# A change to a kernel

A Trainium2 kernel in raw Bass. Each change is traced through the code before it is run; then its result is given, and at the end why.

## The inputs

From the reference program:

~~~python
D_MODEL = 1024
BATCH = 1
SEQ = 512
DEPTH = 2
A_GROUPS = 8
A_GROUP_DIM = 64
A_WIDTH = A_GROUPS * A_GROUP_DIM
A_CHUNK = 128
B_HEADS = 8
B_HEAD_DIM = 64
B_WIDTH = B_HEADS * B_HEAD_DIM
B_BRANCHES = ((128, 1), (512, 4), (2048, 16))
B_BLOCK = 128
C_HEADS = 4
C_DK = 128
C_DV = 256
C_GATE_RANK = 16
C_TAU = 16.0
C_CHUNK = 64
D_FF = 2816
CONV_W = 3
EPS = 1e-6
NEG = -1e30
N_EVEN = (DEPTH + 1) // 2
N_ODD = DEPTH // 2
EVEN_IN = 2 * A_WIDTH + 3 * B_WIDTH
ODD_IN = 2 * C_HEADS * C_DK + 2 * C_HEADS * C_DV + C_GATE_RANK
N_HEADS_ATTN = 8
HEAD_DIM = 64
N_KV_GROUPS = 2
HEADS_PER_GROUP = N_HEADS_ATTN // N_KV_GROUPS
D_ATTN = N_HEADS_ATTN * HEAD_DIM
D_KV = N_KV_GROUPS * HEAD_DIM
D_CONV = D_MODEL - D_ATTN
CONV_WIDTH = 3
CMP_BLOCK = 32
CMP_STRIDE = 16
CMP_OVERLAP = CMP_BLOCK // CMP_STRIDE
CMP_HIDDEN = 256
SEL_BLOCK = 64
SEL_RATIO = SEL_BLOCK // CMP_STRIDE
N_SELECT = 16
WINDOW = 512
Q_BLOCK = 128
ROPE_THETA = 500000.0
ROPE_DIM = HEAD_DIM // 4
NEG_INF = -1e30
def setup_inputs(seed=0):
    out = dict(first_inputs(seed))
    for name, value in second_inputs(seed + 1).items():
        if name != "x":
            out[name + "_2"] = value
    return out
def setup_inputs(seed=0):
    import zlib
    import numpy as np
    out = dict(_drawn_inputs(seed))
    spreads = {}
    factors = {'ev_a_ln_b': 8.0,
     'ev_q_g': 5.195,
     'ev_k_g': 4.489,
     'ffn_conv_b': 4.357,
     'cmp_pe_k_2': 8.0,
     'cmp_pe_v_2': 2.941,
     'ffn2_norm_post_2': 2.714}
    for name, (base, spread) in spreads.items():
        noise = np.random.default_rng([zlib.crc32(name.encode()), seed]).standard_normal(out[name].shape)
        drawn = base * np.exp(spread * noise) if base else spread * noise
        out[name] = __import__('jax').numpy.asarray(drawn.astype(out[name].dtype))
    for name, factor in factors.items():
        out[name] = (out[name] * factor).astype(out[name].dtype)
    return out
~~~

## The kernel

This version passes the check below. Parts that the changes do not touch are left out, as marked.

~~~python
from contextlib import ExitStack
import numpy as np
import concourse.bass as bass
from concourse import mybir
F32 = mybir.dt.float32
F32R = mybir.dt.float32r
I32 = mybir.dt.int32
ALU = mybir.AluOpType
ACT = mybir.ActivationFunctionType
AX = mybir.AxisListType
P = 128
T = 512
# ... lines 13 to 22 left out
RING = 4
AHEAD = 2
# ... lines 25 to 47 left out
class Count:
# ... lines 49 to 53 left out
    def __call__(self, sem, k=1):
# ... lines 55 to 57 left out
    def skip(self, sem, k=1):
        self.n[id(sem)] = self.n.get(id(sem), 0) + k
    def loop(self, eng, trips, body):
        before, marks = dict(self.n), (self.chunk, self.group)
        body(Nowhere(), 0)
        per = {k: v - before.get(k, 0) for k, v in self.n.items() if v != before.get(k, 0)}
        moved = (self.chunk - marks[0], self.group - marks[1])
        self.n, (self.chunk, self.group) = dict(before), marks
        with eng.Fori(0, trips, 1) as i:
            self.per, self.i = per, i
            body(eng, i)
        self.per, self.i = {}, None
        self.n = {**before, **{k: before.get(k, 0) + trips * v for k, v in per.items()}}
        self.chunk, self.group = marks[0] + trips * moved[0], marks[1] + trips * moved[1]
# ... lines 72 to 83 left out
class Core:
    def __init__(self, nc, ctx):
# ... lines 86 to 101 left out
        self.stage, o = at("stage", [RING, CHUNK], RAW)
        self.w_lo, _ = at("w_lo", [RING, KT, CW], RAW, F32R)
        self.w_hi, o = at("w_hi", [RING, KT, CW], o, F32R)
# ... lines 105 to 111 left out
        self.gate, o = at("gate", [2, T + 2], o)
# ... lines 113 to 132 left out
        self.ev_p = [at(f"ev_p{i}", [2, T], o)[0] for i, o in enumerate((M2, M2 + 4096, M2 + 10240))]
# ... lines 134 to 160 left out
        self.b_den, _ = at("b_den", [4, 4], M1 + 24064)
# ... lines 162 to 169 left out
        self.b_pT, _ = at("b_pT", [2, 2, T], M2 + 12288)
# ... lines 171 to 193 left out
        def sem(name):
            return ctx.enter_context(nc.semaphore(name))
# ... lines 196 to 259 left out
        self.o_ready = sem("o_ready")
        self.reset_loaded = sem("reset_loaded")
        self.od_mask_loaded = sem("od_mask_loaded")
        self.wa_loaded = sem("wa_loaded")
        self.silu_ready = sem("silu_ready")
        self.abs_ready = sem("abs_ready")
        self.ln_ready = sem("ln_ready")
        self.decay_ready = sem("decay_ready")
        self.left_ready = sem("left_ready")
        self.od_exp = sem("od_exp")
        self.o_copied = sem("o_copied")
        self.od_chain = sem("od_chain")
        self.nsa_free = sem("nsa_free")
        self.pos_loaded = sem("pos_loaded")
        self.b_masks_loaded = sem("b_masks_loaded")
        self.w2_loaded = sem("w2_loaded")
        self.angle_ready = sem("angle_ready")
        self.trig_ready = sem("trig_ready")
        self.kc_taken = sem("kc_taken")
        self.pairs_loaded = sem("pairs_loaded")
        self.gates_turned = sem("gates_turned")
        self.gates_taken = sem("gates_taken")
        self.a_ready = sem("a_ready")
        self.a_hi_done = sem("a_hi_done")
        self.a_lo_done = sem("a_lo_done")
        self.cmp_taken = sem("cmp_taken")
        self.cmp_gelu = sem("cmp_gelu")
        self.cmp_turned = sem("cmp_turned")
        self.cmp_hT = sem("cmp_hT")
        self.cmp_out = sem("cmp_out")
        self.cmp_copied = sem("cmp_copied")
        self.kv_taken = sem("kv_taken")
        self.rope_ps = sem("rope_ps")
        self.rope_read = sem("rope_read")
        self.q_taken = sem("q_taken")
        self.half_sq = sem("half_sq")
        self.half_ssq = sem("half_ssq")
        self.half_std = sem("half_std")
        self.half_done = sem("half_done")
        self.conv_done = sem("conv_done")
        self.nsa_step = sem("nsa_step")
        self.masks_turned = sem("masks_turned")
        self.half_spread = sem("half_spread")
        self.half_rstd = sem("half_rstd")
        self.a_cmp_norm = sem("a_cmp_norm")
# ... lines 305 to 310 stand in the diff
        self.a_prob = sem("a_prob")
        self.a_probT = sem("a_probT")
        self.a_pv = sem("a_pv")
        self.a_cmp_sub = sem("a_cmp_sub")
        self.a_cmp_exp = sem("a_cmp_exp")
        self.a_gate_exp = sem("a_gate_exp")
        self.a_val = sem("a_val")
        self.spread_ready = sem("spread_ready")
        self.rstd_copied = sem("rstd_copied")
        self.bank0_done = sem("bank0_done")
        self.p_sqa = sem("p_sqa")
        self.p_sqb = sem("p_sqb")
        self.p_yg = sem("p_yg")
        self.p_add = sem("p_add")
        self.p_total = sem("p_total")
        self.zeros_ready = sem("zeros_ready")
        self.turn_loaded = sem("turn_loaded")
        self.gate_ready = sem("gate_ready")
        self.conv_tap = sem("conv_tap")
        self.conv_sum = sem("conv_sum")
        self.act_ready = sem("act_ready")
        self.val_ready = sem("val_ready")
        self.hid_hi_done = sem("hid_hi_done")
        self.hid_lo_done = sem("hid_lo_done")
        self.w_loaded = [ctx.enter_context(nc.semaphore(f"w_loaded{i}")) for i in range(RING)]
def carry(e, c, scalar=False, turn=0):
    if scalar:
        e.activation(c.stat[:, 13:14], c.eps, ACT.Copy)
    else:
        e.memset(c.stat[:, 24 + turn:25 + turn], 0.0)
def chunk_products(pe, n, c, acc, hi, lo, nk, k0=0, start=True, stop=True, wait_k=None, mt=2, at={}):
    s = n.chunk % RING
    if n.chunk > 0:
        pe.wait_ge(c.w_lo_done, n(c.w_lo_done))
    for k in range(nk):
        if n.chunk == 0 and k % 2 == 0:
            pe.wait_ge(c.part_lo, k // 2 + 1)
        if k in at:
            at[k]()
        if wait_k is not None:
            pe.wait_ge(wait_k, n(wait_k))
        for m in range(mt):
            w = (c.w_hi[:, s, k, m * P:(m + 1) * P], c.w_lo[:, s, k, m * P:(m + 1) * P])
            r = (hi[:, k0 + k, :], lo[:, k0 + k, :])
            for j, (a, b) in enumerate(((1, 0), (0, 1), (0, 0))):
# ... lines 356 to 359 left out
def token_products(pe, n, c, acc, at={}):
    s = n.chunk % RING
    pe.wait_ge(c.w_lo_done, n(c.w_lo_done))
    for k in range(KT):
        if k in at:
            at[k]()
        for t in range(TT):
            out = acc[:, t // 2, t % 2 * CW:(t % 2 + 1) * CW]
            r = slice(t * P, (t + 1) * P)
            for j, (x, w) in enumerate(((c.h_hi, c.w_lo), (c.h_lo, c.w_hi), (c.h_hi, c.w_hi))):
# ... lines 370 to 394 left out
        last = pe.matmul(bank[:, i:i + 1], src[:, i * P:(i + 1) * P], ones[:, 0:1],
                         start=start and i == 0, stop=stop and i == TT - 1)
# ... lines 397 to 403 left out
        last = pe.matmul(bank[:, i * P:(i + 1) * P], cols[:, i:i + 1].to_broadcast([P, P]), c.ident[:, :],
                         start=True, stop=True)
# ... lines 406 to 411 left out
def first_pair(pe, n, c, accs):
    slots = [n.chunk % RING, (n.chunk + 1) % RING]
# ... lines 414 to 431 left out
def first_chunk(pe, n, c, acc):
    s = n.chunk % RING
# ... lines 434 to 446 left out
def chunk_halves(pe, n, c, acc, hi, lo, nk, k0, start, mid):
    s = n.chunk % RING
    pe.wait_ge(c.w_lo_done, n(c.w_lo_done))
    for m in range(2):
        for k in range(nk):
# ... lines 452 to 455 left out
            for j, (a, b) in enumerate(((1, 0), (0, 1), (0, 0))):
# ... lines 457 to 472 left out
def ffn_in_tensor(pe, n, c):
# ... lines 474 to 479 left out
    n.loop(pe, 4, lambda e, i: (pair(e, 2 * i), pair(e, 2 * i + 1)))
    pair(pe, FPAIRS - 1)
def ffn_down_tensor(pe, n, c, post):
    c.result_slot[post] = n.slot()
    for g in range(4):
        acc = group_slot(pe, n, c)
        for j, nk in enumerate(DOWN_K):
# ... lines 487 to 502 left out
def split_next(act, n, c):
    s = n.chunk % RING
    act.wait_ge(c.w_loaded[s], n(c.w_loaded[s], 16))
    act.activation(c.w_hi[:, s, :, :].rearrange("p k n -> p (k n)"), c.stage[:, s, :], ACT.Copy)\
# ... lines 507 to 511 left out
def norm_copy(act, n, c):
# ... lines 513 to 515 left out
    act.activation(c.rstd[:, :], c.m[1][:, :], ACT.Copy).then_inc(c.rstd_copied, 1)
def next_h_scalar(act, n, c, m, ready, norm):
    if ready is not None:
        act.wait_ge(ready, n(ready))
    for j in range(2):
        col = PC["norm"] + norm * 8
        act.activation(tile(c.h_hi, 2 * m + j), tile(c.x, 2 * m + j), ACT.Copy,
# ... lines 523 to 526 left out
def ffn_in_scalar(act, n, c, conv):
    def pair(e, i, last=False):
        e.wait_ge(c.gate_ready, n(c.gate_ready))
        if conv is not None:
            for j in range(2):
                f = 2 * i + j
                col = PC["fcw"] + conv * FT * 3
                e.activation(c.sq[:, j, :], c.gate[:, j, 0:T], ACT.Identity,
# ... lines 535 to 538 left out
        else:
            e.activation(c.sq[:, :, :], c.gate[:, :, 2:], ACT.Silu).then_inc(c.act_ready, 1)
# ... lines 541 to 544 left out
        e.activation(two(c.hid_hi, i), c.val[:, :, :], ACT.Copy).then_inc(c.hid_hi_done, 1)
# ... lines 546 to 550 left out
    n.loop(act, (FPAIRS - 1) // 2, lambda e, i: (pair(e, 2 * i), pair(e, 2 * i + 1)))
    pair(act, FPAIRS - 1, True)
def result_scalar(act, n, c, chunks, norm, post):
# ... lines 554 to 559 left out
    for m in range(4):
# ... lines 561 to 563 left out
        if m < 3:
            act.wait_ge(c.chunk_done, n.chunk - AHEAD)
# ... lines 566 to 571 left out
        else:
# ... lines 573 to 576 left out
            act.wait_ge(c.chunk_done, n.chunk - AHEAD)
# ... lines 578 to 583 left out
    for k in range(KT):
        act.wait_ge(c.x_ready, n(c.x_ready))
        col = PC["norm"] + norm * 8 + k
        act.activation(c.h_hi[:, k, :], c.x[:, k, :], ACT.Copy, scale=c.par[:, col:col + 1])\
# ... lines 588 to 628 left out
def ffn_in_vector(dve, n, c, conv):
    rstd = over_tiles(c.rstd[:, :])
    def pair(e, i, extra=False):
        e.wait_ge(c.chunk_done, n(c.chunk_done))
        e.tensor_tensor(c.gate[:, :, 2:], c.ps[n.slot()][:, :, :], rstd, ALU.mult)\
# ... lines 634 to 636 left out
        if conv is not None:
            e.memset(c.gate[:, :, 0:2], 0.0).then_inc(c.gate_ready, 1)
            for j in range(2):
                e.wait_ge(c.conv_tap, n(c.conv_tap))
                for k in (1, 2):
# ... lines 642 to 644 left out
                    e.scalar_tensor_tensor(c.sq[:, j, :], c.gate[:, j, k:k + T],
# ... lines 646 to 648 left out
        else:
            e.memset(c.gate[:, :, 0:2], 0.0).then_inc(c.gate_ready, 1)
# ... lines 651 to 665 left out
    n.loop(dve, FPAIRS - 1, lambda e, i: pair(e, i + 1))
# ... lines 667 to 748 left out
def even_tensor(pe, n, c, norm):
# ... lines 750 to 752 left out
    def z(**kw):
        chunk_products(pe, n, c, group_slot(pe, n, c), c.h_hi, c.h_lo, KT, **kw)
# ... lines 755 to 790 left out
        for hh in range(2):
# ... lines 792 to 797 left out
        for hh in range(2):
# ... lines 799 to 845 left out
def even_scalar(act, n, c, norm, a, out):
# ... lines 847 to 881 left out
    def high(m):
        act.wait_ge(c.mixed, n(c.mixed))
        act.activation(c.hid_hi[:, m, :], c.ev_u[:, m, :], ACT.Copy).then_inc(c.hid_hi_done, 1)
    def exps(s):
        m, i = EV_STEPS[s]
        for hh in range(2):
# ... lines 888 to 892 left out
    def copies(s):
        m, i = EV_STEPS[s]
        for hh in range(2):
            act.wait_ge(c.probT_ready, 2 * s + hh + 1)
            act.activation(c.ev_pT[:, s % 2, hh, 0:(i + 1) * P], c.m[hh][:, 0:(i + 1) * P], ACT.Copy)\
# ... lines 898 to 922 left out
    for s in range(2, EV_N + 5):
        if s >= 4 and s - 4 < EV_N and ev_ends(s - 4):
            m = EV_STEPS[s - 4][0]
            act.wait_ge(c.pair_ready, m + 1)
            act.activation(c.hid_hi[:, 4 + m, :], c.m[2 + m % 2][:, :], ACT.Copy).then_inc(c.hid_hi_done, 1)
# ... lines 928 to 1003 left out
        for hh in range(2):
# ... lines 1005 to 1014 left out
        for hh in range(2):
# ... lines 1016 to 1068 left out
def odd_tensor(pe, n, c, norm):
# ... lines 1070 to 1127 left out
    def z(**kw):
        chunk_products(pe, n, c, group_slot(pe, n, c), c.h_hi, c.h_lo, KT, **kw)
# ... lines 1130 to 1146 left out
def odd_scalar(act, n, c, norm, a, out):
# ... lines 1148 to 1164 left out
    def keys(h):
        act.wait_ge(c.ks_turned, n(c.ks_turned))
        act.activation(c.od_kstoks[:, h, :], c.m[3][:, :], ACT.Copy).then_inc(c.kstok_ready, 1)
# ... lines 1168 to 1174 left out
    def gate(h):
# ... lines 1176 to 1178 left out
    def high(h):
        act.wait_ge(c.mixed, n(c.mixed))
        act.activation(c.hid_hi[:, 2 * h:2 * h + 2, :], head_out(c, h)[:, :, :], ACT.Copy).then_inc(c.hid_hi_done, 1)
# ... lines 1182 to 1205 left out
    gate(0)
# ... lines 1207 to 1212 left out
    gate(1)
# ... lines 1214 to 1219 left out
    gate(2)
# ... lines 1221 to 1224 left out
    gate(3)
# ... lines 1226 to 1375 left out
def nsa_steps():
    return ([(i, m, (br,)) for i in (3, 2) for m in range(4) for br in range(2)]
            + [(i, m, (0, 1)) for i in (1, 0) for m in range(4)])
STEPS = nsa_steps()
N_STEPS = len(STEPS)
EXPS = [2 * len(brs) for _, _, brs in STEPS]
def exps_until(s):
    return sum(EXPS[:s])
def group_starts(s):
    return s == 0 or STEPS[s][0] != STEPS[s - 1][0]
def group_ends(s):
    return s == N_STEPS - 1 or STEPS[s][0] != STEPS[s + 1][0]
def score_view(c, l, s):
    return c.mp[1] if s == 0 else c.ps[(s - 1 + c.score_slot[l]) % 2]
def step_prob(c, s, hh, r):
    i, _, brs = STEPS[s]
    w = (i + 1) * P
    return c.b_p[:, s % 3, hh, r * w:(r + 1) * w]
def nsa_tensor(pe, n, c, l, norm, post):
    def z(**kw):
        chunk_products(pe, n, c, group_slot(pe, n, c), c.h_hi, c.h_lo, KT, **kw)
    def compressed(kv):
        acc = group_slot(pe, n, c)
        pe.wait_ge(c.a_lo_done, n(c.a_lo_done))
        for half in range(2):
            s = n.chunk % RING
            pe.wait_ge(c.w_lo_done, n(c.w_lo_done))
            for k in range(KT):
# ... lines 1404 to 1406 left out
                for q, (a, b) in enumerate(((1, 0), (0, 1), (0, 0))):
# ... lines 1408 to 1421 left out
                last = pe.matmul(c.m[3][:, 0:BOTH], c.b_w2k[:, k, :], c.b_hT[:, k, :, 0, 0:N_CMP],
                                 start=k == 0, stop=k == 1)
        else:
            for g in range(2):
                for k in range(2):
                    last = pe.matmul(c.m[3][:, g * HD:(g + 1) * HD], c.b_hT[:, k, g, :, :], c.b_w2v[:, k, :],
                                     start=k == 0, stop=k == 1)
        last.then_inc(c.cmp_out, 1)
    def turn_k():
        pe.wait_ge(c.kv_taken, n(c.kv_taken))
        pe.matmul(c.m[1][:, :], c.b_turn[:, :], c.b_kv[:, 0, :], start=True, stop=True)\
            .then_inc(c.rope_ps, 1)
    def turn_v():
        for t in range(TT):
            last = pe.transpose(c.m[3][:, t * P:(t + 1) * P], c.b_kv[:, 1, t * P:(t + 1) * P], c.ident[:, :])
        last.then_inc(c.tok_ready, 1)
    def turn_q(j):
        pe.wait_ge(c.q_taken, n(c.q_taken))
        for k in range(2):
            last = pe.matmul(c.m[1 - j + k][:, :], c.b_turn[:, :], c.b_q[:, 2 * j + k, :], start=True, stop=True)
        last.then_inc(c.rope_ps, 1)
    def rope_was_read():
        pe.wait_ge(c.rope_read, n(c.rope_read))
    def gates_turn():
        pe.wait_ge(c.gates_taken, n(c.gates_taken))
        for t in range(TT):
            last = pe.transpose(c.m[1][:, t * 24:(t + 1) * 24], c.acc[0:24, 0, t * P:(t + 1) * P],
                                c.ident[0:24, 0:24])
        last.then_inc(c.gates_turned, 1)
    def scores(s):
        i, m, brs = STEPS[s]
        w = (i + 1) * P
        bank = score_view(c, l, s)
        if s < 3:
            pe.wait_ge(c.group_taken, n.group - (s < 2))
        else:
            pe.wait_ge(c.a_max, 64 * l + exps_until(s - 1))
        for r, br in enumerate(brs):
            for hh in range(2):
                rows = slice(HD * hh, HD * hh + HD)
                last = pe.matmul(bank[:, hh, r * w:(r + 1) * w], c.b_qr[rows, m, i * P:(i + 1) * P],
                                 c.b_k[rows, br, 0:w], start=True, stop=True)
        last.then_inc(c.a_score, 1)
    def turn(s):
# ... lines 1466 to 1479 stand in the diff
                for hh in range(2):
                    last = pe.matmul(c.m[2 + i % 2][HD * hh:HD * hh + HD, m * P:(m + 1) * P],
                                     c.b_va[:, br, j, hh, :], c.b_pT[:, s % 2, hh, t * P:(t + 1) * P],
                                     start=False, stop=group_ends(s) and r == len(brs) - 1 and j == i)
        if group_ends(s):
            last.then_inc(c.a_pv, 1)
    def compressed_scores():
        pe.wait_ge(c.cmp_copied, 2 * l + 1)
        pe.wait_ge(c.masks_turned, 2 * (l + 1))
        for i in range(TT):
            for m in range(4):
                for hh in range(2):
                    rows = slice(HD * hh, HD * hh + HD)
                    pe.matmul(c.mp[1][:, hh, i * P + m * 32:i * P + (m + 1) * 32],
                              c.b_q[rows, m, i * P:(i + 1) * P], c.b_kc[rows, :],
                              start=i == 0 and m == 0, stop=False)
        for hh in range(2):
            last = pe.matmul(c.mp[1][:, hh, :], c.b_identr[:, :],
                             c.b_cmask[:, :, :, :].rearrange("p i m k -> p (i m k)"), start=False, stop=True)
        last.then_inc(c.a_score, 1)
    def compressed_prob_turn():
        pe.wait_ge(c.a_cmp_norm, l + 1)
        for hh in range(2):
            for i in range(TT):
                last = pe.transpose(c.m[hh][:, i * P:(i + 1) * P], c.b_p[:, 2, hh, i * P:(i + 1) * P],
                                    c.ident[:, :])
# ... lines 1506 to 1512 stand in the diff
            pe.wait_ge(c.a_oT, 4 * l + 2 - i)
        for m in range(4):
            for hh in range(2):
                pe.matmul(c.m[2 + i % 2][HD * hh:HD * hh + HD, m * P:(m + 1) * P], c.b_vbd[:, hh, m, :],
                          c.b_pcT[:, hh, i * P:(i + 1) * P], start=m == 0, stop=False)
    def half_sums():
        pe.wait_ge(c.a_sum, 5 * l + 1)
        token_sums(pe, c.m[2], c.ones, c.acc[:, 0, :], True, True).then_inc(c.half_ssq, 1)
    def half_spread():
        pe.wait_ge(c.half_rstd, n(c.half_rstd))
        spread_columns(pe, c, c.m[2], c.col[:, 0:4]).then_inc(c.half_spread, 1)
    first_pair(pe, n, c, [group_slot(pe, n, c), extra_slot(n, c)])
    chunk_products(pe, n, c, slot_after_extra(pe, n, c), c.h_hi, c.h_lo, KT, at={1: lambda: spread(pe, n, c)})
    chunk_products(pe, n, c, slot_after_extra(pe, n, c), c.h_hi, c.h_lo, KT)
    pe.wait_ge(c.turn_loaded, 16 * (l + 1))
    turn_k()
    turn_v()
    compressed(0)
    z()
    pe.wait_ge(c.tok_copied, n(c.tok_copied))
    compressed_turn(0)
    compressed(1)
    rope_was_read()
    turn_q(0)
    compressed_out(0)
    z()
    pe.wait_ge(c.cmp_copied, n(c.cmp_copied))
    compressed_turn(1)
    z(mt=1)
    compressed_out(1)
    rope_was_read()
    turn_k()
    pe.wait_ge(c.cmp_copied, n(c.cmp_copied))
    turn_v()
    z()
    rope_was_read()
    gates_turn()
    z()
    pe.wait_ge(c.a_gate_exp, l + 1)
    turn_q(1)
    pe.wait_ge(c.tok_copied, n(c.tok_copied))
    compressed_scores()
    z()
    rope_was_read()
# ... lines 1557 to 1560 left out
    for s in range(2, N_STEPS + 3):
        if s < N_STEPS:
# ... lines 1563 to 1567 left out
        if 2 <= s < N_STEPS + 2:
            turn(s - 2)
        if s >= 3:
            if group_starts(s - 3):
                compressed_values(STEPS[s - 3][0])
            values(s - 3)
    def half(acc, s, k0, start, stop, at={}):
        for k in range(k0, k0 + 4):
            if k in at:
                at[k]()
            for m in range(2):
                w = (c.w_hi[:, s, k, m * P:(m + 1) * P], c.w_lo[:, s, k, m * P:(m + 1) * P])
                r = (c.hid_hi[:, k, :], c.hid_lo[:, k, :])
                for j, (a, b) in enumerate(((1, 0), (0, 1), (0, 0))):
# ... lines 1582 to 1591 left out
    slots = [n.chunk % RING, (n.chunk + 1) % RING]
# ... lines 1593 to 1598 left out
    first = n(c.hid_lo_done, 4) - 4
    tile_done = {k: (lambda k=k: pe.wait_ge(c.hid_lo_done, first + k + 1)) for k in range(4)}
# ... lines 1601 to 1606 left out
def nsa_scalar(act, n, c, l, norm, post, a, out):
# ... lines 1608 to 1614 left out
    act.activation(c.rstd[:, :], c.m[1][:, :], ACT.Copy).then_inc(c.rstd_copied, 1)
# ... lines 1616 to 1627 left out
    act.activation(c.b_identr[:, :], c.ident[:, :], ACT.Copy).then_inc(c.masks_turned, 1)
    act.activation(c.b_cmask[:, :, :, :], c.b_cmask0[:, :, :, :], ACT.Copy)\
        .then_inc(c.masks_turned, 1)
    def token_values(b):
        act.wait_ge(c.tok_ready, n(c.tok_ready))
        act.activation(c.b_va[:, b, :, :, :], c.m[3][:, :].rearrange("p (t g d) -> p t g d", t=TT, g=2),
                       ACT.Copy).then_inc(c.tok_copied, 1)
    def rounded(kv):
        act.wait_ge(c.a_ready, n(c.a_ready, 2))
        act.activation(c.b_a_hi[:, kv, 0:16 * BOTH], c.b_flat[:, 0:16 * BOTH], ACT.Copy)\
# ... lines 1638 to 1641 left out
    def turned_h():
        act.wait_ge(c.cmp_turned, n(c.cmp_turned))
        for k in range(2):
            last = act.activation(
                c.b_hT[:, k, :, :, 0:N_CMP],
                c.m[3][:, k * BOTH:(k + 1) * BOTH].rearrange("p (g n) -> p g n", g=2).unsqueeze(2)
                .to_broadcast([P, 2, 4, N_CMP]), ACT.Copy)
# ... lines 1649 to 1664 left out
    split_next(act, n, c)
    act.wait_ge(c.zeros_ready, l + 1)
    turned_h()
    act.wait_ge(c.cmp_out, n(c.cmp_out))
    for g in range(2):
        r = slice(HD * g, HD * g + HD)
        last = act.activation(c.b_kc[r, 0:N_CMP], c.m[3][r, g * N_CMP:(g + 1) * N_CMP], ACT.Copy)
    last.then_inc(c.cmp_copied, 1)
    gelu(1)
    split_next(act, n, c)
    split_next(act, n, c)
    turned_h()
    split_next(act, n, c)
    act.wait_ge(c.cmp_out, n(c.cmp_out))
    for m in range(4):
        r = slice(32 * m, 32 * m + 32)
        last = act.activation(c.b_vbd[r, :, m, :], c.m[3][r, 0:P].rearrange("p (g d) -> p g d", g=2), ACT.Copy)
    last.then_inc(c.cmp_copied, 1)
    token_values(1)
    split_next(act, n, c)
    act.wait_ge(c.gates_turned, n(c.gates_turned))
    act.activation(c.b_g[:, :, :].rearrange("p t h -> p (t h)"), c.m[1][:, 0:TT * 24], ACT.Exp, scale=-1.0)\
        .then_inc(c.a_gate_exp, 1)
    split_next(act, n, c)
    act.wait_ge(c.a_cmp_sub, l + 1)
    act.dma_start(c.b_amask[:, :], a["b_amask"]).then_inc(c.b_masks_loaded, 16)
    act.activation(c.b_p[:, 2, :, :], c.b_p[:, 2, :, :], ACT.Exp).then_inc(c.a_cmp_exp, 1)
    split_next(act, n, c)
    for hh in range(2):
        act.wait_ge(c.a_probT, 50 * l + hh + 1)
        act.activation(c.b_pcT[:, hh, :], c.m[hh][:, :], ACT.Copy).then_inc(c.a_copied, 1)
    split_next(act, n, c)
    groups = 0
    half_done = n(c.half_done, 2)
    for s in range(N_STEPS + 4):
        if s >= 4 and group_ends(s - 4):
            i = STEPS[s - 4][0]
            bank = c.m[2 + i % 2][:, :].rearrange("p (m q) -> p m q", m=4)
            act.wait_ge(c.a_pv, 4 * l + groups + 1)
            act.activation(c.b_oT[:, :, i * P:(i + 1) * P], bank, ACT.Copy)
            if groups >= 1:
                act.wait_ge(c.a_sum, 5 * l + 1 + groups)
            act.activation(c.sq[:, 0, :].rearrange("p (m q) -> p m q", m=4), bank, ACT.Square).then_inc(c.a_oT, 1)
            groups += 1
# ... lines 1709 to 1717 stand in the diff
            for hh in range(2):
                for r, br in enumerate(brs):
                    u = 2 * hh + br
                    act.wait_ge(c.a_max, 64 * l + exps_until(s) + hh * len(brs) + r + 1)
                    act.activation(step_prob(c, s, hh, r), step_prob(c, s, hh, r), ACT.Exp, scale=-1.0,
                                   bias=c.b_nmax[:, s % 4, u:u + 1],
                                   accum_out=c.b_den[:, s % 4, u:u + 1]).then_inc(c.a_prob, 1)
        if s == 3:
            act.wait_ge(c.conv_done, n(c.conv_done))
            for j in range(2):
                act.activation((c.sq, c.val)[j][:, :, :], c.b_y[:, 2 * j:2 * j + 2, :], ACT.Square)\
                    .then_inc(c.half_sq, 1)
        if s == 6:
            act.wait_ge(c.half_ssq, n(c.half_ssq))
            act.activation(c.col[:, 0:4], c.m[2][:, 0:4], ACT.Sqrt, bias=c.eps, scale=1.0 / 512)\
                .then_inc(c.half_std, 1)
        if 11 <= s < 15:
            if s == 11:
                act.wait_ge(c.half_done, half_done)
            col = PC["con"] + 4 * l + s - 11
            act.activation(c.hid_hi[:, s - 7, :], c.b_y[:, s - 11, :], ACT.Copy, scale=c.par[:, col:col + 1])\
                .then_inc(c.hid_hi_done, 1)
        if s == N_STEPS:
            act.activation(c.col[:, 4:5], c.eps, ACT.Sqrt)
    act.wait_ge(c.half_ssq, n(c.half_ssq))
    act.activation(c.col[:, 0:4], c.m[0][:, 0:4], ACT.Sqrt, bias=c.eps, scale=1.0 / 512).then_inc(c.half_std, 1)
    for m in range(4):
        act.wait_ge(c.a_val, 4 * l + m + 1)
        act.activation(c.hid_hi[:, m, :], c.b_oT[:, m, :], ACT.Copy).then_inc(c.hid_hi_done, 1)
    n.skip(c.group_taken, 14)
    result_scalar(act, n, c, 1, norm, post)
def nsa_vector(dve, n, c, l, norm, post):
    def take(dst, scale=1.0, extra=False):
        dve.wait_ge(c.chunk_done, n(c.chunk_done))
        dve.scalar_tensor_tensor(dst, (c.mp[1] if extra else c.ps[n.slot()])[:, :, :], scale, over_tiles(c.rstd[:, :]),
                                 ALU.mult, ALU.mult).then_inc(c.group_taken, 1)
        n.group += 1
        n.flip += extra
        dve.wait_ge(c.group_taken, n(c.group_taken))
    def signal(sem):
        dve.memset(c.stat[:, 8:9], 0.0).then_inc(sem, 1)
    def step(ins):
        ins.then_inc(c.nsa_step, 1)
        dve.wait_ge(c.nsa_step, n(c.nsa_step))
    def angle(t, quarter):
        turns = c.gate[:, 0, 0:T]
        step(dve.tensor_scalar(turns, c.b_ang[:, :], float(1 / (2 * np.pi)), quarter, ALU.mult, ALU.add))
        step(dve.tensor_scalar(turns, turns, ROUND, None, ALU.add))
        step(dve.tensor_scalar(turns, turns, ROUND, None, ALU.subtract))
        step(dve.scalar_tensor_tensor(t[:, :], turns, -TWO_PI[0], c.b_ang[:, :], ALU.mult, ALU.add))
        step(dve.scalar_tensor_tensor(t[:, :], turns, -TWO_PI[1], t[:, :], ALU.mult, ALU.add))
        step(dve.scalar_tensor_tensor(t[:, :], turns, -TWO_PI[2], t[:, :], ALU.mult, ALU.add))
        step(dve.tensor_scalar(t[:, :], t[:, :], float(2 * np.pi * quarter), 3.1415925, ALU.add, ALU.min))
        dve.tensor_scalar(t[:, :], t[:, :], -3.1415925, None, ALU.max).then_inc(c.angle_ready, 1)
    def rope_k(b):
# ... lines 1773 to 1777 left out
        step(dve.tensor_tensor(k, k, c.b_ang[:, :], ALU.add))
    def rope_q(j):
# ... lines 1780 to 1788 left out
        step(dve.tensor_tensor(q, q, c.val[:, :, :], ALU.add))
# ... lines 1790 to 1808 left out
    def conv(j):
        u = c.b_u[j]
        step(dve.tensor_tensor(u[:, :, :], u[:, :, :], c.val[:, :, :], ALU.mult))
        for m in (2 * j, 2 * j + 1):
            w = [c.par[:, PC["cw"] + 12 * l + 4 * k + m:][:, 0:1] for k in range(3)]
            step(dve.tensor_scalar(c.b_y[:, m, :], u[:, m % 2, :], w[2], None, ALU.mult))
            for k, s in ((1, 1), (0, 2)):
                step(dve.scalar_tensor_tensor(c.b_y[:, m, s:], u[:, m % 2, 0:T - s], w[k],
# ... lines 1817 to 1824 left out
    def gated(j):
        y = c.b_y[:, 2 * j:2 * j + 2, :]
        step(dve.tensor_tensor(y, y, c.val[:, :, :], ALU.mult))
# ... lines 1828 to 1835 left out
    step(dve.tensor_copy(c.b_ang[:, :], c.b_pos[:, :]))
    step(dve.tensor_scalar(c.b_ang[:, :], c.b_ang[:, :], c.par[:, PC["freq"]:PC["freq"] + 1], None,
# ... lines 1838 to 1850 left out
    take(c.b_q[:, 0:2, :], HD ** -0.5)
    signal(c.q_taken)
    hidden(1)
    rope_q(0)
    take(c.b_kv[:, :, :])
    signal(c.kv_taken)
    dve.wait_ge(c.chunk_done, n(c.chunk_done))
    dve.tensor_tensor(c.acc[0:24, 0, :], c.ps[n.slot()][0:24, 0, :], c.rstd[0:24, :], ALU.mult)\
        .then_inc(c.group_taken, 1)
    n.group += 1
    dve.wait_ge(c.group_taken, n(c.group_taken))
    signal(c.gates_taken)
    rope_k(1)
    take(c.b_q[:, 2:4, :], HD ** -0.5)
    signal(c.q_taken)
    dve.wait_ge(c.a_gate_exp, l + 1)
    g = c.b_g[:, :, :].rearrange("p t h -> p (t h)")
    step(dve.tensor_scalar(g, g, 1.0, None, ALU.add))
    step(dve.reciprocal(g, g))
    step(dve.tensor_scalar(c.b_g[:, 0, 0:8], c.b_g[:, 0, 0:8], c.b_valid[:, 0:1], None, ALU.mult))
    take(c.b_u[1][:, :, :])
    rope_q(1)
    cells = c.mp[1][:, :, :].rearrange("p b (r k) -> p (b r) k", k=32)
    prob = c.b_p[:, 2, :, :].rearrange("p b (r k) -> p (b r) k", k=32)
    cst = c.b_cst[:, :, :].rearrange("p b r -> p (b r)")
    dve.wait_ge(c.a_score, 25 * l + 1)
    step(dve.tensor_reduce(cst, cells, AX.X, ALU.max, negate=True))
    dve.tensor_tensor(prob, cells, cst.unsqueeze(2).to_broadcast([P, 32, 32]), ALU.add)\
        .then_inc(c.a_cmp_sub, 1)
    dve.wait_ge(c.a_cmp_exp, l + 1)
    step(dve.tensor_reduce(cst, prob, AX.X, ALU.add))
    step(dve.reciprocal(cst, cst))
    rows = c.b_cst[:, :, :].rearrange("p h (i m) -> p h i m", i=TT)
    step(dve.tensor_tensor(rows, rows, c.b_g[:, :, 0:8].rearrange("p i (h m) -> p h i m", h=2), ALU.mult))
    dve.tensor_tensor(prob, prob, cst.unsqueeze(2).to_broadcast([P, 32, 32]), ALU.mult)\
        .then_inc(c.a_cmp_norm, 1)
    take(c.val[:, :, :])
    conv(1)
    take(c.val[:, :, :])
    gated(0)
    def shares(s):
        i, m, brs = STEPS[s]
        w = (i + 1) * P
        dve.wait_ge(c.a_prob, 64 * l + exps_until(s + 1))
# ... lines 1895 to 1907 stand in the diff
        dve.wait_ge(c.a_oT, 4 * l + g + 1)
        dve.tensor_reduce(c.acc[:, 1, i * P:(i + 1) * P], c.sq[:, 0, :].rearrange("p (m q) -> p q m", m=4), AX.X,
                          ALU.add).then_inc(c.a_sum, 1)
    for s in range(N_STEPS + 5):
        if s == 2:
            take(c.val[:, :, :])
            gated(1)
            signal(c.conv_done)
        if s < N_STEPS:
            i, _, brs = STEPS[s]
            w = (i + 1) * P
            dve.wait_ge(c.a_score, 25 * l + s + 2)
            if s == 0:
                dve.wait_ge(c.b_masks_loaded, 48 * (l + 1))
            if s >= 2:
                dve.wait_ge(c.a_probT, 50 * l + 2 * s - 2)
            for hh in range(2):
                for r, br in enumerate(brs):
                    dve.tensor_tensor_reduce(step_prob(c, s, hh, r), score_view(c, l, s)[:, hh, r * w:(r + 1) * w],
                                             c.b_amask[:, T - w:T], -1.0, 3e38, ALU.add, ALU.min,
# ... lines 1928 to 1933 stand in the diff
            dve.tensor_tensor(c.acc[:, 0, :], c.sq[:, 0, :], c.sq[:, 1, :], ALU.add).then_inc(c.a_sum, 1)
        if s >= 5 and s - 5 < N_STEPS and group_ends(s - 5):
            group_sums(s - 5)
        if s == 7:
            dve.wait_ge(c.half_std, n(c.half_std))
            dve.reciprocal(c.col[:, 0:4], c.col[:, 0:4]).then_inc(c.half_rstd, 1)
        if 9 <= s < 11:
            if s == 9:
                dve.wait_ge(c.half_spread, n(c.half_spread))
            x = c.b_y[:, 2 * s - 18:2 * s - 16, :]
            dve.tensor_tensor(x, x, over_tiles(c.m[2][:, :]), ALU.mult).then_inc(c.half_done, 1)
        if s == 11:
            dve.wait_ge(c.half_done, n(c.half_done, 2))
        if 12 <= s < 16:
            m = s - 12
            col = PC["con"] + 4 * l + m
            dve.wait_ge(c.hid_hi_done, n(c.hid_hi_done))
            dve.scalar_tensor_tensor(c.hid_lo[:, 4 + m, :], c.b_y[:, m, :], c.par[:, col:col + 1],
                                     c.hid_hi[:, 4 + m, :].bitcast(F32), ALU.mult, ALU.subtract)\
                .then_inc(c.hid_lo_done, 1)
    dve.wait_ge(c.half_std, n(c.half_std))
    dve.reciprocal(c.col[:, 0:4], c.col[:, 0:4]).then_inc(c.half_rstd, 1)
    dve.wait_ge(c.half_spread, n(c.half_spread))
    for m in range(TT + 1):
        if m < TT:
            col = PC["aon"] + 4 * l + m
            dve.scalar_tensor_tensor(c.b_oT[:, m, :], c.b_oT[:, m, :], c.par[:, col:col + 1], c.m[1][:, :],
                                     ALU.mult, ALU.mult).then_inc(c.a_val, 1)
        if m >= 1:
            dve.wait_ge(c.a_val, 4 * l + m)
            dve.wait_ge(c.hid_hi_done, n(c.hid_hi_done))
# ... lines 1965 to 1970 stand in the diff
        c = Core(nc, ctx)
        block = ctx.enter_context(nc.Block())
        def each_chunk(eng, n, body):
            for s in range(RING):
                body(eng, s, s, True)
            rounds = n_chunks // RING
            n.loop(eng, rounds - 1, lambda e, i: [body(e, RING * (i + 1) + s, s, False) for s in range(RING)])
            for s in range(n_chunks % RING):
                body(eng, rounds * RING + s, s, False)
        @block.sync
        def _(sp):
            n = Count()
            sp.dma_start(c.par[:, :], a["par"]).then_inc(c.params_loaded, 16)
            first = a["w"][0:1, :, :].rearrange("o p n -> (o p) n")
            for p in range(PARTS):
                sp.dma_start(two(c.x, p), a["xT"][:, 2 * p:2 * p + 2, :]).then_inc(c.x_part[p], 16)
                sp.dma_start(c.stage[:, 0, p * PART:(p + 1) * PART], first[:, p * PART:(p + 1) * PART])\
                    .then_inc(c.w_part[p], 16)
            def load(e, chunk, s, first):
                if first and s == 0:
                    return
                if not first:
                    e.wait_ge(c.chunk_done, n(c.chunk_done))
                e.dma_start(c.stage[:, s, :], a["w"][bass.ds(chunk, 1), :, :]
                            .rearrange("o p n -> (o p) n")).then_inc(c.w_loaded[s], 16)
            each_chunk(sp, n, load)
        @block.gpsimd
        def _(pool):
            n = Count()
            def low_part(e, chunk, s, first):
                if first and s == 0:
                    for p in range(PARTS):
                        e.wait_ge(c.part_hi, p + 1)
                        k = slice(2 * p, 2 * p + 2)
                        e.tensor_tensor(c.w_lo[:, 0, k, :].rearrange("p k n -> p (k n)"),
                                        c.stage[:, 0, p * PART:(p + 1) * PART],
                                        c.w_hi[:, 0, k, :].rearrange("p k n -> p (k n)").bitcast(F32),
                                        ALU.subtract).then_inc(c.part_lo, 1)
                    return
                e.wait_ge(c.w_hi_done, n(c.w_hi_done))
                for k in range(0, KT, 2):
                    last = e.tensor_tensor(c.w_lo[:, s, k:k + 2, :].rearrange("p k n -> p (k n)"),
                                           c.stage[:, s, k * CW:(k + 2) * CW],
# ... lines 2014 to 2020 stand in the diff
            for kind, kw in plan:
                TENSOR[kind](pe, n, c, **kw)
        @block.scalar
        def _(act):
            n = Count()
            act.dma_start(c.ident[:, :], a["ident"]).then_inc(c.ident_loaded, 16)
            act.dma_start(c.blockones[:, :], a["blockones"]).then_inc(c.blockones_loaded, 16)
            act.dma_start(c.ones[:, :], a["ones"]).then_inc(c.ones_loaded, 16)
            act.wait_ge(c.params_loaded, 16)
            for kind, kw in plan:
                SCALAR[kind](act, n, c, a=a, out=out, **kw)
        @block.vector
        def _(dve):
            n = Count()
            dve.wait_ge(c.params_loaded, 16)
            for l in range(2):
                for f in (0, 2):
                    at = PC["post"] + 8 * (3 * l + f)
                    dve.tensor_scalar(c.par[:, at:at + 8], c.par[:, at:at + 8], 0.5, None, ALU.mult)
            dve.memset(c.eps, EPS).then_inc(c.eps_ready, 1)
            for kind, kw in plan:
                VECTOR[kind](dve, n, c, **kw)
def first_scalar(act, n, c, norm, a, out):
    for p in range(PARTS):
        act.wait_ge(c.w_part[p], 16)
        act.activation(c.w_hi[:, 0, 2 * p:2 * p + 2, :].rearrange("p k n -> p (k n)"),
                       c.stage[:, 0, p * PART:(p + 1) * PART], ACT.Copy).then_inc(c.part_hi, 1)
        act.wait_ge(c.x_part[p], 16)
        for k in (2 * p, 2 * p + 1):
            col = PC["norm"] + norm * 8 + k
            act.activation(c.h_hi[:, k, :], c.x[:, k, :], ACT.Copy, scale=c.par[:, col:col + 1])\
                .then_inc(c.h_hi_done, 1)
    n.chunk += 1
    act.wait_ge(c.eps_ready, 1)
    split_next(act, n, c)
    for m, t in enumerate((c.acc, c.sq, c.val, c.sq)):
        if m == 3:
            act.wait_ge(c.acc_ready, n(c.acc_ready, 2))
        act.activation(t[:, :, :], two(c.x, m), ACT.Square).then_inc(c.sq_ready, 1)
    n.skip(c.acc_ready, 2)
def first_vector(dve, n, c, norm):
    for k in range(KT):
        col = PC["norm"] + norm * 8 + k
        dve.wait_ge(c.h_hi_done, n(c.h_hi_done))
# ... lines 2065 to 2089 left out
TENSOR = {"nsa": nsa_tensor, "odd": odd_tensor, "even": even_tensor, "first": nothing, "free": nothing, "ffn": ffn_tensor, "last": nothing}
SCALAR = {"free": nothing, "nsa": nsa_scalar, "odd": odd_scalar, "even": even_scalar, "first": first_scalar, "ffn": ffn_scalar, "last": last_scalar}
VECTOR = {"free": free_vector, "nsa": nsa_vector, "odd": odd_vector, "even": even_vector, "first": first_vector, "ffn": ffn_vector, "last": nothing}
def plan_phases():
    plan = [("first", dict(norm=0)), ("even", dict(norm=1)), ("ffn", dict(conv=0, norm=2, post=None)),
            ("odd", dict(norm=3)), ("ffn", dict(conv=1, norm=4, post=None))]
    for l in range(2):
        after = 4 + 3 * (l + 1) if l == 0 else None
        plan += [("ffn", dict(conv=None, norm=5 + 3 * l, post=3 * l)), ("free", {}),
                 ("nsa", dict(l=l, norm=6 + 3 * l, post=3 * l + 1)),
                 ("ffn", dict(conv=None, norm=after, post=3 * l + 2))]
    return plan + [("last", {})]
# ... lines 2102 to 2109 left out
def ffn_chunks(gate, up, down):
    g, u = weight_chunks(gate), weight_chunks(up)
# ... lines 2112 to 2114 left out
def all_chunks(a):
# ... lines 2116 to 2124 left out
    for l in range(2):
        out += ffn_chunks(*(a[f"ffn1_w_{x}_2"][l] for x in ("gate", "up", "down")))
# ... lines 2127 to 2139 left out
        out += ffn_chunks(*(a[f"ffn2_w_{x}_2"][l] for x in ("gate", "up", "down")))
    return np.concatenate(out + [np.zeros((AHEAD, P, CHUNK), np.float32)])
def parameters(a):
# ... lines 2143 to 2147 left out
    for l in range(2):
        norms += [a["ffn1_norm_pre_2"][l], a["mix_norm_pre_2"][l], a["ffn2_norm_pre_2"][l]]
        for i, x in enumerate(("ffn1", "mix", "ffn2")):
# ... lines 2151 to 2153 left out
    for i, g in enumerate(norms):
# ... lines 2155 to 2167 left out
def constants():
# ... lines 2169 to 2171 left out
    times = sum(((dist >= 0) & (dist <= window) & (dist % step == 0)).astype(int)
                for window, step in ((128, 1), (512, 4), (2048, 16)))
# ... lines 2174 to 2185 left out
    return dict(
# ... lines 2187 to 2192 left out
def kernel(**inputs):
# ... lines 2194 to 2210 left out
    args = {k: nc.dram_tensor(f"in_{k}", v.shape, _mybir.dt.from_np(v.dtype), kind="ExternalInput").ap()
            for k, v in arrays.items()}
    out = nc.dram_tensor("out_x", [P, KT, T], _mybir.dt.float32, kind="ExternalOutput").ap()
# ... lines 2214 to 2217 left out
~~~

## The check

Each version is built for the chip and then run in the instruction-level simulator with its race detector on. The run must end, and the outputs must be finite and agree with the reference within bounds. A version can fail by a data race, a semaphore race, a deadlock, NaN or inf, wrong values, a read of memory that it has not written, or a refusal by the build. The simulator fills memory that was never written with NaN and refuses most reads of bytes that still belong to an earlier tile.

## Change 1, to the kernel above

~~~diff
--- before.py
+++ after.py
@@ -305,6 +305,8 @@
         self.a_oT = sem("a_oT")
         self.a_copied = sem("a_copied")
         self.a_norm = sem("a_norm")
+        self.a_share = sem("a_share")
+        self.a_copied_b = sem("a_copied_b")
         self.a_score = sem("a_score")
         self.a_max = sem("a_max")
         self.a_sum = sem("a_sum")
@@ -1466,14 +1468,18 @@
         i, m, brs = STEPS[s]
         for hh in range(2):
             pe.wait_ge(c.a_norm, 2 * (N_STEPS * l + s) + hh + 1)
-            pe.wait_ge(c.a_copied, 50 * l + 2 * s + hh + 1)
+            if hh == 0 or s == 0:
+                pe.wait_ge(c.a_copied, 26 * l + s + 1 + (s > 0 or hh))
+            else:
+                pe.wait_ge(c.a_copied_b, N_STEPS * l + s)
             for t in range(len(brs) * (i + 1)):
                 last = pe.transpose(c.m[hh][:, t * P:(t + 1) * P], c.b_p[:, s % 3, hh, t * P:(t + 1) * P],
                                     c.ident[:, :])
             last.then_inc(c.a_probT, 1)
     def values(s):
         i, m, brs = STEPS[s]
-        pe.wait_ge(c.a_copied, 50 * l + 2 * s + 4)
+        pe.wait_ge(c.a_copied, 26 * l + s + 3)
+        pe.wait_ge(c.a_copied_b, N_STEPS * l + s + 1)
         for r, br in enumerate(brs):
             for j in range(i + 1):
                 t = r * (i + 1) + j
@@ -1506,7 +1512,7 @@
             last.then_inc(c.a_probT, 1)
     def compressed_values(i):
         if i == 3:
-            pe.wait_ge(c.a_copied, 50 * l + 2)
+            pe.wait_ge(c.a_copied, 26 * l + 2)
         if i == 2:
             pe.wait_ge(c.half_done, n(c.half_done, 2))
         if i < 2:
@@ -1709,9 +1715,8 @@
         if 2 <= s < N_STEPS + 2:
             i, m, brs = STEPS[s - 2]
             w = (i + 1) * P * len(brs)
-            for hh in range(2):
-                act.wait_ge(c.a_probT, 50 * l + 2 * s - 2 + hh + 1)
-                act.activation(c.b_pT[:, (s - 2) % 2, hh, 0:w], c.m[hh][:, 0:w], ACT.Copy).then_inc(c.a_copied, 1)
+            act.wait_ge(c.a_probT, 50 * l + 2 * s - 1)
+            act.activation(c.b_pT[:, (s - 2) % 2, 0, 0:w], c.m[0][:, 0:w], ACT.Copy).then_inc(c.a_copied, 1)
         if s < N_STEPS:
             i, m, brs = STEPS[s]
             w = (i + 1) * P
@@ -1895,13 +1900,12 @@
         den = c.b_den[:, s % 4, :].rearrange("p (h b) -> p h b", h=2)[:, :, brs[0]:brs[-1] + 1]
         gate = c.b_g[:, i, 8 + 4 * m:12 + 4 * m].rearrange("p (h b) -> p h b", h=2)[:, :, brs[0]:brs[-1] + 1]
         step(dve.reciprocal(den, den))
-        step(dve.tensor_tensor(den, den, gate, ALU.mult))
-        for hh in range(2):
-            for r, br in enumerate(brs):
-                p = step_prob(c, s, hh, r)
-                u = 2 * hh + br
-                last = dve.tensor_scalar(p, p, c.b_den[:, s % 4, u:u + 1], None, ALU.mult)
-            last.then_inc(c.a_norm, 1)
+        dve.tensor_tensor(den, den, gate, ALU.mult).then_inc(c.a_share, 1)
+    def turned(s):
+        i, m, brs = STEPS[s]
+        w = (i + 1) * P * len(brs)
+        dve.wait_ge(c.a_probT, 50 * l + 2 * s + 4)
+        dve.tensor_copy(c.b_pT[:, s % 2, 1, 0:w], c.m[1][:, 0:w]).then_inc(c.a_copied_b, 1)
     def group_sums(s):
         g = 3 - STEPS[s][0]
         i = STEPS[s][0]
@@ -1928,6 +1932,8 @@
                                              c.b_nmax[:, s % 4, 2 * hh + br:2 * hh + br + 1]).then_inc(c.a_max, 1)
         if 1 <= s <= N_STEPS:
             shares(s - 1)
+        if 2 <= s < N_STEPS + 2:
+            turned(s - 2)
         if s == 4:
             dve.wait_ge(c.half_sq, n(c.half_sq, 2))
             step(dve.tensor_tensor(c.sq[:, :, :], c.sq[:, :, :], c.val[:, :, :], ALU.add))
@@ -1965,6 +1971,17 @@
             dve.tensor_tensor(c.hid_lo[:, m - 1, :], c.b_oT[:, m - 1, :], c.hid_hi[:, m - 1, :].bitcast(F32),
                               ALU.subtract).then_inc(c.hid_lo_done, 1)
     result_vector(dve, n, c, 1, norm, post)
+PHASE_CHUNKS = dict(first=0, even=14, ffn=34, odd=17, free=0, nsa=20, last=0)
+def nsa_pool(pool, c, l):
+    for s in range(N_STEPS):
+        i, m, brs = STEPS[s]
+        pool.wait_ge(c.a_share, N_STEPS * l + s + 1)
+        for hh in range(2):
+            for r, br in enumerate(brs):
+                u = 2 * hh + br
+                p = step_prob(c, s, hh, r)
+                last = pool.tensor_scalar(p, p, c.b_den[:, s % 4, u:u + 1], None, ALU.mult)
+            last.then_inc(c.a_norm, 1)
 def build(nc, a, out, plan, n_chunks):
     ctx = ExitStack()
     with ctx:
@@ -2014,7 +2031,22 @@
                                            c.w_hi[:, s, k:k + 2, :].rearrange("p k n -> p (k n)").bitcast(F32),
                                            ALU.subtract)
                 last.then_inc(c.w_lo_done, 1)
-            each_chunk(pool, n, low_part)
+            def low_parts(a, b):
+                while a < b and (a < RING or a % RING):
+                    low_part(pool, a, a % RING, a < RING)
+                    a += 1
+                rounds = (b - a) // RING
+                n.loop(pool, rounds, lambda e, i: [low_part(e, a + RING * i + s, s, False) for s in range(RING)])
+                for k in range(a + RING * rounds, b):
+                    low_part(pool, k, k % RING, False)
+            made = seen = 0
+            for kind, kw in plan:
+                seen += PHASE_CHUNKS[kind]
+                if kind == "nsa":
+                    low_parts(made, seen)
+                    made = seen
+                    nsa_pool(pool, c, kw["l"])
+            low_parts(made, n_chunks)
         @block.tensor
         def _(pe):
             n = Count()
~~~

### Trace

1. The hunks in order.
- Core gains the semaphores `a_share` and `a_copied_b`.
- `turn(s)` and `values(s)` on the tensor engine get new thresholds: `26 * l + ...` on `a_copied`, `N_STEPS * l + ...` on `a_copied_b`.
- `compressed_values(3)` waits for `26 * l + 2`.
- The scalar step loop copies only `c.m[0]` to `b_pT[:, s % 2, 0]`.
- `shares` ends with a `den * gate` that increments `a_share`. The scaling of `b_p` leaves VectorE.
- New `turned(s)` on VectorE copies `c.m[1]` to `b_pT[:, s % 2, 1]` and increments `a_copied_b`. It is called at iteration `s + 2`.
- New `PHASE_CHUNKS` and `nsa_pool`: GpSimd scales `b_p` by `b_den` and increments `a_norm`.
- GpSimd's `each_chunk(pool, n, low_part)` becomes `low_parts` ranges, with `nsa_pool` after each range that ends in an nsa phase.

2. Counts. `STEPS` has 2*4*2 + 8 = 24 entries. `a_copied` per layer is 2 (`b_pcT`) + 24 = 26. At l = 0, `turn(0)` needs 1 then 2, the two compressed copies. `turn(1)`, hh 0, needs 1+1+1 = 3: step 0's copy is the third. `turn(23)` needs 25, which is step 22's copy. For hh 1, `a_copied_b >= s` means `turned(s-1)` is done. `values(23)` needs 26 and 24. `a_copied` starts at 26 and `a_copied_b` at 24 in layer 1. `a_norm` still gets two per step, 48 per layer. All agree.

3. Does VectorE overwrite `b_pT[:, s%2, 1]` under a reader? `turned(s)` waits `a_probT >= 50*l + 2*s + 4`, the second turn of step s. In tensor order iteration s+2 issues `turn(s)` and then `values(s-1)`, so `values(s-2)` came before `turn(s)`. The Trainium skill's TensorE page states that matmuls start and complete in program order, so the increment of `turn(s)` covers that read. The copy from `c.m[1]` beside ScalarE's copy from `c.m[0]` uses different banks `m[0]` and `m[1]`; the next turn into `m[1]` waits for `a_copied_b`. Closed.

4. Does GpSimd's read and write of `b_p` have order? The exponentials precede it through `a_prob`, which `shares` waits for before `a_share`. The tensor engine waits on `a_norm`. VectorE's reuse of slot `s % 3` waits `a_probT >= 50*l + 2*s - 2`, which is `turn(s-3)`, itself after `a_norm` of that step. `b_den[:, s % 4]` is rewritten four steps later, after the maxima of step s+4, which wait for `turn(s+1)`; the scaling of s is finished by then. The operands are SBUF only, so GpSimd may take them. Consecutive Pool instructions scale disjoint parts, and each partition stays on its own core. One point is the increment on the last of several unwaited scalings for two branches. Each Q7 core takes the Pool instructions in order on its own partitions, and completion needs all eight cores and drained writes, so this closes for the engine's own order.

5. Does the step pipeline itself cycle? At iteration s VectorE does maxima(s) (needs `turn(s-3)`), `shares(s-1)` (needs exponentials s-1), then `turned(s-2)` (needs `turn(s-2)`, thus `a_norm` of s-2, thus `a_share` of s-2, issued an iteration earlier). ScalarE's iteration s-1 needs `turn(s-3)`. First trips s = 2: `turned(0)` needs `a_share` 1, given at s = 1. Last: s = 25 gives `turned(23)`. No cycle while GpSimd reaches `nsa_pool`.

6. When does GpSimd reach it? By the plan, chunks before the first nsa are 14 (even) + 34 + 17 + 34 + 34 = 133. With nsa, `seen` = 153. So `low_parts(0, 153)` runs first, and only then `nsa_pool(pool, c, 0)`. The loop runs 4 unrolled, 37 rounds of 4 to 152, then chunk 152. Each `low_part` begins with `e.wait_ge(c.w_hi_done, n(c.w_hi_done))`. So GpSimd needs the high parts of chunks 133 to 152 before it scales anything.

7. What are the 20 chunks? The widths are 512 for q, 768 for keys and values, 24 gates, and 1536 for the convolution: 2 + 3 + 1 + 6 = 12 chunks of 256 columns. The two compressors take 2 each ("for half in range(2)"), giving 16. The output product from 1024 to 1024 takes 4. So 20 includes the output chunks 149 to 152, consumed by the tensor engine after the step loop. The other entries check alike: even 10 + 4, odd 13 + 4, ffn 22 + 12.

8. Does ScalarE split chunks 151 and 152 before its step loop? `first_scalar` counts chunk 0 and calls `split_next` once, so it runs two chunks ahead, `AHEAD = 2`. The range `for s in range(N_STEPS + 4)` in `nsa_scalar` is printed in full and holds no `split_next`. After it come the `hid_hi` copies and `result_scalar(act, n, c, 1, norm, post)`, whose body is partly left out.

9. Could all 20 have been split before the loop, in the unprinted parts of `nsa_scalar`? `result_scalar` waits `act.wait_ge(c.chunk_done, n.chunk - AHEAD)` for each of four groups, one chunk each. For the wait to name the group's own completion, ScalarE's `n.chunk` must be 133 + 19 = 152 at group 0 (wait 150) and 155 at group 3 (wait 153). It therefore advances inside `result_scalar`, one per group, and enters with 151 counted, i.e. chunks 0 to 150 split. Were chunks 151 and 152 already split, the same advance would make group 3's wait 155, meaning chunks of the following ffn, which need the normalised result of this phase; the passing code would hang. So chunks 151 and 152 get their high parts in `result_scalar`, after the loop.

10. Follow that to the engines.
- GpSimd waits at chunk 151 for `w_hi_done`, before `nsa_pool`.
- ScalarE gives it only after the step loop. In that loop the copy at s = 2 waits `a_probT >= 3`.
- The tensor engine's `turn(0)` waits `a_norm >= 1`, now incremented only in `nsa_pool`.
- VectorE likewise stops, at iteration 2 in `turned(0)` (`a_probT >= 4`).

Every engine waits on another: GpSimd on ScalarE, ScalarE on the tensor engine, the tensor engine on GpSimd. No schedule escapes, since each wait stands in one engine's program order. Before the change GpSimd had no part in the steps, and VectorE made `a_norm`, so the same wait for chunk 151 was harmless.

11. Remaining places. The second range starts at 153, unrolls to 156, then loops; the last ends at `n_chunks`. The indices and slots fit: `a % RING` is 0 at each loop start. The weight counts stay linear, so no fault arises there.

12. Weighing: the new counts, buffers and banks in steps 2 to 5 hold. The placement of `nsa_pool` behind the low parts of the output chunks closes a cycle in the first nsa phase, certain on every schedule. It rests on ScalarE's two-chunk lead, inferred from `result_scalar`'s waits, since its split lines are left out. The forecast is a deadlock.

Verdict before the run: it deadlocks (chance of passing: 8 in 100).

### Result

The version deadlocked.

~~~text
DeadlockException: Deadlock detected!
simulate(): machine quiescent with 22 timeline(s) still parked — deadlock:
  core 0 I-14106: parked on SemWait { wait: SyncWait { sync_type: semaphore, id: 224, ant_name: Some("a_probT"), wait_mode: sem_ge_imm, wait_value: Some(3), wait_reg: None }, receive_overhead_ns: 8 }
  core 0 I-16353: parked on SemWait { wait: SyncWait { sync_type: semaphore, id: 224, ant_name: Some("a_probT"), wait_mode: sem_ge_imm, wait_value: Some(4), wait_reg: None }, receive_overhead_ns: 7 }
  core 0 I-17671: parked on SemWait { wait: SyncWait { sync_type: semaphore, id: 120, ant_name: Some("chunk_done"), wait_mode: sem_ge_reg, wait_value: None, wait_reg: Some("SP_tmp_173") }, receive_overhead_ns: 0 }
[cut]
~~~

## Trying a fix

Step 10's cycle is what ran: `a_probT` 3 is layer 0's `turn(0)` hh 0 awaited by the ScalarE copy, and 4 is hh 1 awaited by `turned(0)`; the `chunk_done` wait is SP's load. The scaling must precede the low parts of output chunks 149 to 152. The message is cut.

~~~diff
--- before.py
+++ after.py
@@ -2044,6 +2044,6 @@
                 seen += PHASE_CHUNKS[kind]
                 if kind == "nsa":
-                    low_parts(made, seen)
-                    made = seen
+                    low_parts(made, seen - 4)
+                    made = seen - 4
                     nsa_pool(pool, c, kw["l"])
             low_parts(made, n_chunks)
~~~

GpSimd now finishes chunk 148, the last input chunk, then scales; 149 to 152 follow, and their products stand after the step loop. The ranges become 0 to 149, 149 to 237 and 237 on, each aligned by the unrolled head, so indices and counts stay whole. The remaining risk is the left-out step-loop lines: a `half_sums` or `half_spread` placed early could close a second cycle through `turned`. That seems unlikely. Chance of passing: 83 in 100.

The patched version passed the check.

The pass confirms that removing GpSimd's early wait ends the cycle, and that the step loop needs no low part past chunk 148; where chunks 149 to 152 are split it does not show, and no chip ran it. The printed part of the message shows neither GpSimd's wait nor the tensor engine's, so those two sides of the cycle rest on the code and on this pass. The cause's "must precede the low parts of output chunks 149 to 152" is too wide: by step 9, 151 and 152 suffice. The patch cures with more order than needed, giving up early low parts of 149 and 150.

## Why change 1 failed

An engine runs its program in order, so work that other engines await must not stand behind a wait that only their progress after that work can satisfy. The rule comes from the code's program order and waits. Before the change VectorE made the increments of `a_norm`, so GpSimd's early wait held nobody. A chip would hang too: the Trainium skill's hang page names unsatisfiable semaphore waits as a cause. That is not run.

The trace in hindsight. The forecast was right. Step 10 decided it, on the order found in step 6 and the two-chunk lead of steps 8 and 9. One sentence of step 6 is false in a detail: not each `low_part` begins with the `w_hi_done` wait, since chunk 0 waits on `part_hi` and returns; the forecast does not rest on it. Steps 7 and 9 rested on left-out lines: the split of the 20 chunks, and where chunks 151 and 152 get their high parts. The patched version, with its first range ending at 149, agrees with both but does not settle the second, since it defers chunks 149 and 150 as well. It keeps the counts, banks and buffers of steps 2 to 5, so the check finds no fault in them there; that settles nothing about the chip.

To carry over. When work on a consumer's critical path is given to an engine that also prepares weights ahead, compare the last chunk it must prepare first with the last chunk its producer can release before that work is done.
